# A change to a kernel

A Trainium2 kernel in raw Bass. Each change is traced through the code before it is run; then its result is given, and at the end why.

## The inputs

From the reference program:

~~~python
D_MODEL = 1024
BATCH = 1
SEQ = 512
DEPTH = 2
HEAD_DIM = 64
N_Q_HEADS = 8
N_KV_HEADS = 2
GQA_GROUP = N_Q_HEADS // N_KV_HEADS
WINDOW = 128
ROPE_THETA = 10000.0
RET_HEADS = 4
RET_QK_DIM = 128
RET_V_DIM = 2 * RET_QK_DIM
RET_CHUNK = 128
RET_THETA = 10000.0
D_FF = 4 * D_MODEL
EPS = 1e-6
ATT_Q = N_Q_HEADS * HEAD_DIM
ATT_KV = N_KV_HEADS * HEAD_DIM
RET_QK = RET_HEADS * RET_QK_DIM
RET_V = RET_HEADS * RET_V_DIM
SPLIT_SIZES = (ATT_Q, ATT_KV, ATT_KV, RET_QK, RET_QK, RET_V, RET_V, D_MODEL, D_MODEL)
W_IN = sum(SPLIT_SIZES)
SPLIT_POINTS = tuple(int(v) for v in np.cumsum(SPLIT_SIZES)[:-1])
CHUNK = 64
Q_BLOCK = 128
ATT_HEADS = 8
ATT_HEAD_DIM = 64
IDX_HEADS = 8
IDX_DIM = 64
TOPK_MAX = 256
ROPE_THETA_2 = 500000.0
ROPE_FRACTION_DIV = 4
GLA_HEADS = 4
GLA_DK = 128
GLA_DV = 256
GLA_GATE_RANK = 16
GLA_TAU = 16.0
D_FF_2 = 2816
CONV_WIDTH = 3
LN_EPS = 1e-5
DN_ALPHA = (2.0 * DEPTH) ** 0.25
DN_BETA = (8.0 * DEPTH) ** -0.25
IDXQ_WIDTH = IDX_HEADS * IDX_DIM
def setup_inputs(seed=0):
    out = dict(first_inputs(seed))
    for name, value in second_inputs(seed + 1).items():
        if name != "x":
            out[name + "_2"] = value
    return out
def setup_inputs(seed=0):
    import zlib
    import numpy as np
    out = dict(_drawn_inputs(seed))
    spreads = {}
    factors = {'sinks': 6.766,
     'gla_b_gate_2': 4.4,
     'gla_norm_g_2': 8.0,
     'b_mix_out_2': 2.699,
     'conv_b_2': 6.002}
    for name, (base, spread) in spreads.items():
        noise = np.random.default_rng([zlib.crc32(name.encode()), seed]).standard_normal(out[name].shape)
        drawn = base * np.exp(spread * noise) if base else spread * noise
        out[name] = __import__('jax').numpy.asarray(drawn.astype(out[name].dtype))
    for name, factor in factors.items():
        out[name] = (out[name] * factor).astype(out[name].dtype)
    return out
~~~

## The kernel

This version passes the check below. Parts that the changes do not touch are left out, as marked.

~~~python
from contextlib import ExitStack
import numpy as np
import concourse.bass as bass
from concourse import mybir
F32 = mybir.dt.float32
F32R = mybir.dt.float32r
I32 = mybir.dt.int32
ALU = mybir.AluOpType
ACT = mybir.ActivationFunctionType
AX = mybir.AxisListType.X
P = 128
D = 1024
S = 512
DEPTH = 2
KD = D // P
NB = S // P
# ... lines 17 to 27 left out
GLA_HEADS, GLA_DK, GLA_DV, GLA_RANK, GLA_TAU = 4, 128, 256, 16, 16.0
# ... lines 29 to 41 left out
def _stream(i):
# ... lines 43 to 61 left out
    for l in range(DEPTH):
        w = i["w_in_2"][l]
        aq, ak, av, iq, ik, iw, gq, gk, gv, glr, gr, ga, gb = np.split(
# ... lines 65 to 70 left out
        gvp, grp = _cols(gv), _cols(gr)
        out += [gvp[0]]
        for h in range(GLA_HEADS - 1):
            out += [gvp[h + 1], grp[h]]
        out += [grp[GLA_HEADS - 1]]
# ... lines 76 to 106 left out
CA = dict(ident=0, ones=128, decay=512, xi=1024, zeta=1536, mask=1540)
CB = dict(ident=0, ones=128, later=384, total=512, inv=514)
CW = 1796
# ... lines 110 to 151 left out
    def after(self, *names, own=True):
        need = {}
        for name in names:
            if name is None or (name not in self.marks and not self.marks.get("complete")):
                continue
            who, n = self.marks[name]
            need[who] = max(need.get(who, 0), n)
        if own:
            need[self.name] = self.n
        for who, n in need.items():
            if n > 0:
                self.eng.wait_ge(self.sems[who], n)
    def done(self, instruction, *name):
        instruction.then_inc(self.sem, 1)
        self.n += 1
        if name:
            self.marks[name if len(name) > 1 else name[0]] = (self.name, self.n)
def program(nc, stream, x_in, consts_in, rot_in, vec_in, wgate_in, pos_in, out, marks):
    ctx = ExitStack()
    with ctx:
# ... lines 172 to 189 left out
        CT = sb("ct", [P, CW])
        ROT = sb("rotary", [P, 2, S])
        VEC = sb("vec", [P, 2, VW])
        ST = sb("stats", [P, 108])
        WG = sb("w_gate", [32, S])
        PS = ctx.enter_context(nc.psum_tensor("ps", [P, 8, S], F32))
# ... lines 196 to 221 left out
        def at_b(l):
            n = DEPTH * NPA + NPB * l
            return dict(iq=n, misc=n + 2, q=n + 3, k=n + 5, v=n + 7, ga=n + 9, gq=n + 13, gk=n + 15, wa=n + 16,
                        gv=n + 19, gb=n + 27, wb=n + 31, wo=n + 35, ff=n + 39)
# ... lines 226 to 231 left out
        def _(sp):
# ... lines 233 to 247 left out
        def _(pool):
# ... lines 249 to 279 left out
        def pairs_a(l):
            out = []
            for i in range(16):
                n, j = i // 4, i % 4
                k0, nk = max(n - 1, 0), min(n + 1, 2)
                out.append(dict(nk=nk * P, q=AR[:, j, n * P:(n + 1) * P], k=AR[:, 4, k0 * P:(k0 + nk) * P],
                                v=lambda kb, k0=k0: AR[:, 5, (k0 + kb) * P:(k0 + kb + 1) * P],
                                mask=CT[:, 1796 - nk * P:1796], sink=2 * j,
# ... lines 288 to 290 left out
        def pairs_b(l):
            out = []
            for i in range(16):
                b, j = i // 4, i % 4
                out.append(dict(nk=(b + 1) * P, q=AR[:, j, b * P:(b + 1) * P], k=AR[:, 4 + j, 0:(b + 1) * P],
                                v=lambda kb, j=j: AR[:, 14 + kb, 2 * j * 64:(2 * j + 2) * 64],
                                mask=mask_b(b), sink=None,
                                ready=[("b", l, "roped", 7)] + [("read", "b", l, "av", p, m) for p in range(2) for m in range(2)],
# ... lines 299 to 313 left out
        def run(work, n=1):
            for _ in range(n):
                next(work, None)
# ... lines 317 to 335 left out
        def _(pe):
# ... lines 337 to 350 left out
            def gemm_tiles(n, kt, ms, xh, xl, ready, name, halves=False):
                s = n % 2
                pe.wait_ge(lo_ready, n + 3)
                for m in range(ms):
# ... lines 355 to 365 left out
                    bank_reader[b] = ("read",) + name(m)
# ... lines 367 to 369 left out
            def gemm(*args):
                for _ in gemm_tiles(*args):
                    pass
            def gemm_first(n, kt, ms, xh, xl, ready, name):
# ... lines 374 to 378 left out
                for k in range(kt):
                    T.after(ready(k), own=False)
                    for m in range(ms):
# ... lines 382 to 384 left out
                        if k == kt - 1:
                            T.done(mm, *name(m))
                            bank_reader[banks[m]] = ("read",) + name(m)
                marks[("panel", n)] = marks[name(ms - 1)]
            def gemm_tok(*args):
                for _ in tok_tiles(*args):
                    pass
            def tok_tiles(n, ready, name, halves=False):
                s = n % 2
                pe.wait_ge(lo_ready, n + 3)
                for t in range(NB):
                    if t % 2 == 0:
                        b = next_bank(name(t // 2))
                        T.after(bank_reader[b], own=False)
                    for k in range(KD):
                        if t == 0:
                            T.after(ready(k), own=False)
                        ps = PS[:, b, (t % 2) * 256:(t % 2) * 256 + 256]
                        xh, xl = XH[:, k, t * P:(t + 1) * P], XL[:, k, t * P:(t + 1) * P]
                        wh, wl = WH[:, s, k * 256:(k + 1) * 256], WL[:, s, k * 256:(k + 1) * 256]
                        pe.matmul(ps, xh, wh, start=(k == 0), stop=False)
                        pe.matmul(ps, xl, wh, start=False, stop=False)
                        mm = pe.matmul(ps, xh, wl, start=False, stop=(k == KD - 1))
                    if t % 2:
                        T.done(mm, *name(t // 2))
                        bank_reader[b] = ("read",) + name(t // 2)
                        if t == NB - 1:
                            marks[("panel", n)] = marks[name(1)]
                    if t % 2 or halves:
                        yield
            def tok_pair(n, name, ready, t, l):
                for p in range(2):
                    yield from tok_tiles(n + p, ready, lambda m: (t, l, name, p, m))
            def column_sums(src, kt, bank, ready, after, name):
                T.after(*after, own=False)
                for k in range(kt):
                    T.after(ready(k), own=False)
                    mm = pe.matmul(PS[:, bank, :], CT[:, 128:256], src(k), start=(k == 0), stop=(k == kt - 1))
                    T.done(mm, *name, k)
                marks[name] = marks[name + (kt - 1,)]
            def token_sums(acc, bank, ready, name):
                T.after(ready, bank_reader[bank], own=False)
                for c in range(NB):
                    mm = pe.matmul(PS[:, bank, c:c + 1], acc[:, c * P:(c + 1) * P], CT[:, 128:129], start=True, stop=True)
                T.done(mm, *name)
            def keep_clock(bank, n):
                T.after(bank_reader[bank], own=False)
                for _ in range(2 * n):
                    pe.matmul(PS[:, bank, 0:2 * P], CT[:, 128:256], CT[:, 0:256], start=True, stop=True)
            def spread(bank, ready, name):
                T.after(ready, bank_reader[bank], own=False)
                for c in range(NB):
                    mm = pe.matmul(PS[:, bank, c * P:(c + 1) * P], ST[:, 104 + c:105 + c].broadcast_to([P, P]), CT[:, 0:128],
# ... lines 438 to 446 left out
            def attention(pairs, l, t, fillers):
# ... lines 448 to 455 left out
                def transposes(i):
                    nk = pairs[i]["nk"]
                    T.after((t, l, "p", i), *[(t, l, "pt_read", i - 1)] if i else bank_reader[6:8], own=False)
                    for v in range(2):
                        for c in range(0, nk, P):
                            mm = pe.transpose(PS[:, 6 + v, c:c + P], probs(i, nk)[:, v, c:c + P], CT[:, 0:128])
# ... lines 462 to 473 left out
                run(fillers, pieces(t)[0])
                scores(2)
                for i in range(16):
# ... lines 477 to 479 left out
                    run(fillers, pieces(t)[i + 1])
# ... lines 481 to 483 left out
                for _ in fillers:
                    pass
# ... lines 486 to 492 left out
            def mixer_gemms(l, w, t, gates):
                ring[0] = 4
                for _ in gates:
                    pass
# ... lines 497 to 501 left out
            def ffn(l, t, ff, groups, kt, base_t, base_d, base_h, h_ready, behind_panel=None, behind_tile=None):
# ... lines 503 to 505 left out
                def first_up():
# ... lines 507 to 511 left out
                    for k, j in steps:
                        if j == 0:
                            T.after(h_ready(k), own=False)
# ... lines 515 to 519 left out
                def up(g, s):
                    n = up_panel(ff, g, per)
                    slot = (up_panel(ff, s if isinstance(g, int) else s + 2, per)) % 2
                    for p in range(2):
                        pe.wait_ge(lo_ready, n + p + 3)
                        if isinstance(g, int) and g == 0 and p == 0:
                            if l or t == "b":
                                pe.wait_ge(up_read, base_t)
                            for k in range(KD):
                                T.after(h_ready(k), own=False)
# ... lines 530 to 593 left out
            for l in range(DEPTH):
# ... lines 595 to 598 left out
                h_ready = lambda k: (t, l, "h_lo", k)
                gemm_first(w["q"], KD, 2, XH, XL, h_ready, lambda m: (t, l, "q", m))
                gemm(w["kv"], KD, 2, XH, XL, h_ready, lambda m: (t, l, "q", 4 + m))
                T.after("consts_a", own=False)
                gemm(w["q"] + 2, KD, 2, XH, XL, h_ready, lambda m: (t, l, "q", 2 + m))
                T.after(("read", t, l, "q", 5), bank_reader[6], own=False)
                for n in range(NB):
                    mm = pe.transpose(PS[:, 6, n * P:(n + 1) * P], AR[:, 18, n * P:(n + 1) * P], CT[:, 0:128])
                T.done(mm, t, l, "v_tok")
                def retention_tiles(p, halves=False):
                    return gemm_tiles(w["rq"] + p, KD, 2, XH, XL, h_ready, lambda m: (t, l, "rqk", 2 * p + m), halves)
                for _ in retention_tiles(0):
                    pass
                bank_reader[6] = (t, l, "v_read")
                def fillers():
                    for p in range(1, 4):
                        yield from retention_tiles(p, True)
                    for p in range(4):
                        yield from gemm_tiles(w["ga"] + p, KD, 2, XH, XL, h_ready, lambda m: (t, l, "ga", 2 * p + m), True)
                    yield from tok_tiles(w["rv0"], h_ready, lambda m: (t, l, "rv", 0, m), True)
# ... lines 619 to 624 left out
                def fillers():
                    for h in range(RET_HEADS):
                        yield from gemm_tiles(w["rv"] + 2 * h + 1, KD, 2, XH, XL, h_ready, lambda m: (t, l, "rg", h, m))
                        if h + 1 < RET_HEADS:
                            yield from tok_tiles(w["rv"] + 2 * h + 2, h_ready, lambda m: (t, l, "rv", h + 1, m))
# ... lines 630 to 633 left out
                fill = fillers()
                for h in range(RET_HEADS):
                    q, k, v = AR[:, 6 + h, :], AR[:, 10 + h, :], values_a(h).rearrange("p a (b e) -> p (a b) e", b=2)
                    run(fill)
                    T.after((t, l, "r_out_read", h - 1) if h else (t, l, "s_read", 15), own=False)
                    for c in range(NB):
# ... lines 640 to 642 left out
                    for c in range(NB):
                        mm = pe.transpose(PS[:, 5, c * P:(c + 1) * P], k[:, c * P:(c + 1) * P], CT[:, 0:128])
# ... lines 645 to 647 left out
                    run(fill)
                    T.after((t, l, "kz", h), ("read", t, l, "rv", h, 0), ("read", t, l, "rv", h, 1),
                            (t, l, "state", h - 1, 3) if h else (t, l, "pt_read", 15), own=False)
                    for c in range(NB - 1):
# ... lines 652 to 654 left out
                    run(fill, 2 if h + 1 < RET_HEADS else 1)
                    T.after((t, l, "rs_decayed", h), (t, l, "qx", h), (t, l, "state", h, 3), own=False)
                    for e in range(2):
                        for c in range(NB):
# ... lines 659 to 666 left out
                run(fill)
# ... lines 668 to 680 left out
            for l in range(DEPTH):
                w, t = at_b(l), "b"
                T.after("consts_b", own=False)
                h_ready = lambda k: (t, l, "x_lo", k)
                for i in range(3):
                    (gemm if i else gemm_first)(w["iq"] + i, KD, 2, XH, XL, h_ready, lambda m: (t, l, "q", tiles_b(i)[m]))
                T.after(("read", t, l, "q", 13), bank_reader[6], own=False)
                for n in range(NB):
                    mm = pe.transpose(PS[:, 6, n * P:(n + 1) * P], AR[:, 18, n * P:(n + 1) * P], CT[:, 0:128])
# ... lines 690 to 699 left out
                for i in range(3, 7):
                    work = gemm_tiles(w["iq"] + i, KD, 2, XH, XL, h_ready, lambda m: (t, l, "q", tiles_b(i)[m]))
                    for j in tiles_b(i):
                        run(work)
                        for u in dots_behind(j):
                            dots(u)
                    run(work)
                bank_reader[4] = bank_reader[5] = (t, l, "dots_read", 10)
                bank_reader[6] = bank_reader[7] = (t, l, "dots_read", 11)
                for _ in tok_pair(w["v"], "av", h_ready, t, l):
                    pass
                for p in range(2):
                    gemm(w["ga"] + p, KD, 2, XH, XL, h_ready, lambda m: (t, l, "ga", 2 * p + m))
                def fillers():
                    for p in range(2, 4):
                        yield from gemm_tiles(w["ga"] + p, KD, 2, XH, XL, h_ready, lambda m: (t, l, "ga", 2 * p + m), True)
                    for p in range(2):
                        yield from gemm_tiles(w["gq"] + p, KD, 2, XH, XL, h_ready, lambda m: (t, l, "gq", 2 * p + m), True)
                    yield from tok_tiles(w["gk"], h_ready, lambda m: (t, l, "gk", 0, m), True)
                attention(pairs_b(l), l, t, fillers())
                T.after((t, l, "glr"), ("w_gate", l), own=False)
                for n in range(NB):
                    T.after((t, l, "s_read", 15) if n < 2 else (t, l, "pt_read", 15), own=False)
                    T.done(pe.matmul(PS[:, 4 + n, :], AR[0:32, 13, n * P:(n + 1) * P], WG[:, :],
                                     start=True, stop=True), t, l, "gate", n)
                for p in range(2):
                    (gemm if p else gemm_first)(w["wa"] + p, 4, 4, YH, YL, lambda k: (t, l, "ao_lo", k),
                                                lambda m: (t, l, "wa", 4 * p + m))
                gemm_tok(w["wa"] + 2, h_ready, lambda m: (t, l, "gk", 1, m))
# ... lines 729 to 745 stand in the diff
                    for h in range(GLA_HEADS):
                        if h + 1 < GLA_HEADS:
                            yield from tok_tiles(w["gv"] + 2 * h + 1, h_ready, lambda m: (t, l, "gv", h + 1, m))
                        yield from gemm_tiles(w["gv"] + min(2 * h + 2, 7), KD, 2, XH, XL, h_ready, lambda m: (t, l, "gr", h, m))
                    yield from gates
                def variance(h):
                    column_sums(lambda e: TMP[:, 0, :], 1, 3, lambda e: (t, l, "o_sq_sum", h),
                                [(t, l, "o_ms_read", h - 1) if h else bank_reader[3]], (t, l, "o_ms", h))
# ... lines 754 to 760 stand in the diff
                        if c % 2 == 0:
                            T.after((t, l, "state", h, c - 2) if c else ((t, l, "state", h - 1, 6) if h else bank_reader[2]),
                                    own=False)
                        T.done(pe.matmul(kv_bank(h, c),
                                         AR[hp:hp + 64, 4 + c // 2, h * P:(h + 1) * P],
                                         v[hp:hp + 64, c // 2, :], start=True, stop=True), t, l, "gkv", h, c)
                    kv(0)
                    kv(1)
                    for c in range(8):
                        T.after((t, l, "state", h, c), (t, l, "o_out_read", h - 1) if h and c == 0 else None, own=False)
                        for e in range(2):
                            mm = pe.matmul(PS[:, 6 + e, c * 64:(c + 1) * 64],
                                           AR[:, 12, (c % 2) * 256 + e * P:(c % 2) * 256 + (e + 1) * P],
                                           YSCR[:, KD + 4 + h, c * 64:(c + 1) * 64], start=True, stop=True)
                        T.done(mm, t, l, "g_out", h, c)
                        if c % 2 == 0 and c + 2 < 8:
                            kv(c + 2)
                            kv(c + 3)
                        if c % 2:
                            run(fill)
                        if c == 1 and h:
                            variance(h - 1)
                run(fill, 2)
                variance(GLA_HEADS - 1)
# ... lines 785 to 805 left out
        def _(act):
# ... lines 807 to 826 left out
            def read(name, dst, func=ACT.Copy, *after, **kw):
                A.after(name, *after)
                A.done(act.activation(dst, bank_of(*name), func, **kw), *(("read",) + name))
# ... lines 830 to 840 left out
            def root(sums, n, eps, name, after):
                A.after(*after)
                e = 96 if eps == EPS else 97
                A.done(act.activation(TMP[:, 3, :], sums, ACT.Sqrt, scale=1.0 / n, bias=ST[:, e:e + 1]), *name)
            def attention(pairs, l, t, fillers):
                def exponentials(i):
                    U, c, pr = pairs[i], 8 * (i % 2), probs(i, pairs[i]["nk"])
                    A.after((t, l, "negmax", i))
                    for v in range(2):
                        if v:
                            A.after()
                        A.done(act.activation(pr[:, v, :], pr[:, v, :], ACT.Exp, bias=ST[:, c + 2 + v:c + 3 + v],
                                              scale=-1.0, accum_out=ST[:, c + 4 + v:c + 5 + v]), t, l, "exp", i)
                    if U["sink"] is not None:
                        A.after()
                        A.done(act.activation(ST[:, c + 6:c + 8], ST[:, c + 6:c + 8], ACT.Exp), t, l, "exp", i)
# ... lines 857 to 865 left out
                run(fillers, tiles_in(t, -1))
                for i in range(17):
# ... lines 868 to 873 left out
                    if i < 16:
                        run(fillers, tiles_in(t, i))
# ... lines 876 to 878 left out
                for _ in fillers:
                    pass
            def gate_reads(l, w, t):
                for p in range(4):
                    hi(w["gb"] + p + 1)
                    for m in range(2):
                        j = 2 * p + m
                        free = (t, l, "r_gated", 3, 1) if j >= 6 else (t, l, "r_ms", 3) if j in (2, 3) else (t, l, "r_gated", 2, 1)
                        read((t, l, "gb", j), SB[:, j, :], ACT.Sigmoid, free if t == "a" else None)
                        yield
            def mixer_gemms(l, w, t, gates, squared=iter(())):
                rot = next_rot(l, t)
                if rot is not None:
                    run(gates, 1)
                    if t == "a":
                        const_dma(act, CT[:, 256:CW], consts_in[1, :, 256:CW], "consts_b")
                        run(gates, 2)
                    const_dma(act, AR[:, 12, :].bitcast(I32), pos_in, ("pos", rot))
                for _ in gates:
                    pass
# ... lines 899 to 913 left out
                for p in range(3):
                    hi(w["wo"] + p + 1)
                    if p:
                        run(squared, 2)
                hi_own(t, l, w["ff"])
                run(squared, 2)
# ... lines 920 to 1017 left out
            def warm_root():
                A.after("eps")
                A.done(act.activation(ST[:, 98:99], ST[:, 96:97], ACT.Sqrt))
            def token_root(bank, ready, name):
                A.after(ready)
                A.done(act.activation(ST[:, 100:104], PS[:, bank, 0:NB], ACT.Sqrt, scale=1.0 / D, bias=ST[:, 96:97]), *name)
            def norm(t, l, which, squared, bank, second_panel, to_x=False):
                for _ in squared:
                    pass
                if (t, l, which) == ("a", 0, "n1"):
                    const_dma(act, CT[:, 256:CW], consts_in[0, :, 256:CW], "consts_a")
# ... lines 1029 to 1037 left out
            const_dma(act, CT[:, 0:256], consts_in[0, :, 0:256], "ident_ones")
            const_dma(act, VEC[:, 0, :], vec_in[0], "vec0")
            for l in range(DEPTH):
# ... lines 1041 to 1048 left out
                for m in range(2):
                    read((t, l, "q", m), AR[:, m, :])
                hi(w["kv"] + 1)
                read((t, l, "q", 4), AR[:, 4, :])
                read((t, l, "q", 5), AR[:, 18, :])
                hi(w["q"] + 3)
                for m in range(2, 4):
                    read((t, l, "q", m), AR[:, m, :])
                A.after((t, l, "v_tok"))
                A.done(act.activation(AR[:, 5, :], PS[:, 6, :], ACT.Copy), t, l, "v_read")
                def retention_reads(p):
                    hi(w["rq"] + p + 1)
                    for m in range(2):
                        read((t, l, "rqk", 2 * p + m), AR[:, 6 + 2 * p + m, :])
                        yield
                def filler_reads():
                    for p in range(1, 4):
                        yield from retention_reads(p)
                    for p in range(4):
                        hi(w["ga"] + p + 1)
                        for m in range(2):
                            read((t, l, "ga", 2 * p + m), G[:, 2 * p + m, :], ACT.Sigmoid)
# ... lines 1071 to 1073 left out
                    for m in range(2):
                        read((t, l, "rv", 0, m), values_a(0)[:, m, :])
                        yield
                for _ in retention_reads(0):
                    pass
# ... lines 1079 to 1084 left out
                def rv_reads(h):
                    hi(w["rv"] + 2 * h + 1)
                    for m in range(2):
                        read((t, l, "rv", h, m), values_a(h)[:, m, :], ACT.Copy, (t, l, "ao_lo", 3),
# ... lines 1089 to 1091 left out
                def retention_fill_reads():
                    for h in range(RET_HEADS):
                        hi(w["rv"] + 2 * h + 2)
                        for m in range(2):
                            read((t, l, "rg", h, m), rg_unit(h, m), ACT.Silu,
                                 (t, l, "r_gated", h - 2, m) if h >= 2 else (t, l, "r_out", h - 1, 1) if h else None)
# ... lines 1098 to 1102 left out
                reads = retention_fill_reads()
                for h in range(RET_HEADS + 1):
                    run(reads)
                    if h < RET_HEADS:
                        A.after((t, l, "rkt", h), (t, l, "kv", h - 1) if h else (t, l, "pt", 15))
                        z = CA["zeta"] + h
                        A.done(act.activation(TMP[:, 1, :], PS[:, 5, :], ACT.Copy, scale=CT[:, z:z + 1]), t, l, "kz", h)
                    if h:
                        root(PS[:, 3, :], RET_V, EPS, (t, l, "r_ms_read", h - 1), [(t, l, "r_ms", h - 1), "eps"])
                    run(reads)
                    if h:
                        for e in range(2):
                            i = 2 * (h - 1) + e
                            split_hi(YH[:, i, :], AR[:, 18 + e, :], [(t, l, "r_gated", h - 1, e), (t, l, "wa", 7)],
                                     (t, l, "r_hi", i))
                    if h < RET_HEADS:
                        run(reads, 2 if h + 1 < RET_HEADS else 1)
# ... lines 1120 to 1126 left out
                squared = norm_squares(t, l, "n2", lambda k: ("read", t, l, "wo", k))
                mixer_gemms(l, w, t, gates, squared)
                def stream_hi(k):
                    A.after(("read", t, l, "wo", k), (t, l, "wo", 7))
                    g = VA["g_mlp"] + k
                    A.done(act.activation(XH[:, k, :], X[:, k, :], ACT.Copy, scale=VEC[:, l % 2, g:g + 1]), t, l, "h2_hi", k)
                run(squared)
# ... lines 1134 to 1138 left out
                for _ in squared:
                    pass
# ... lines 1141 to 1150 left out
            for l in range(DEPTH):
# ... lines 1152 to 1158 left out
                for i in range(7):
                    if i:
                        hi(w["iq"] + i + 1)
                    for j in tiles_b(i):
                        read((t, l, "q", j), AR[:, j if j < 13 else 18, :])
# ... lines 1164 to 1166 left out
                def tok_read(name, p, m):
                    u0 = (14 if name == "av" else 4) + 2 * m
                    A.after((t, l, name, p, m))
                    A.done(act.activation(AR[:, u0:u0 + 2, p * 256:(p + 1) * 256],
                                          bank_of(t, l, name, p, m).rearrange("p (a b) -> p a b", a=2), ACT.Copy),
                           "read", t, l, name, p, m)
# ... lines 1173 to 1176 left out
                def gate_a_reads(p):
                    hi(w["ga"] + p + 1)
                    for m in range(2):
                        read((t, l, "ga", 2 * p + m), G[:, 2 * p + m, :], ACT.Sigmoid)
                        yield
                for p in range(2):
                    for _ in gate_a_reads(p):
                        pass
                def filler_reads():
                    for p in range(2, 4):
                        yield from gate_a_reads(p)
                    for p in range(2):
                        hi(w["gq"] + p + 1)
                        for m in range(2):
                            read((t, l, "gq", 2 * p + m), YSCR[:, KD + 4 + 2 * p + m, :])
                            if (p, m) == (1, 1):
                                hi(w["wa"])
                            yield
                    for m in range(2):
                        tok_read("gk", 0, m)
                        yield
                attention(pairs_b(l), l, t, filler_reads())
                hi(w["wa"] + 1)
                for n in range(NB):
                    A.after((t, l, "gate", n))
                    A.done(act.activation(TMP[:, n, :], PS[:, 4 + n, :], ACT.Abs), t, l, "gate_abs", n)
                for n in range(NB):
                    A.after((t, l, "gate_abs", n), own=False)
                    A.done(act.activation(TMP[:, n, :], TMP[:, n, :], ACT.Exp, scale=-1.0), t, l, "gate_exp", n)
                for n in range(NB):
                    A.after((t, l, "gate_exp", n), own=False)
                    A.done(act.activation(TMP[:, n, :], TMP[:, n, :], ACT.Ln, bias=1.0), t, l, "soft", n)
                for p in range(1, 3):
                    hi(w["wa"] + p + 1)
                for m in range(2):
                    tok_read("gk", 1, m)
# ... lines 1213 to 1222 stand in the diff
                    for m in range(2):
                        A.after((t, l, "gv_mean", h, m), (t, l, "g_out", h - 2, 7) if h >= 2 else None)
                        for c in range(2):
                            e, mean = slice(256 * c, 256 * c + 256), 4 * (h % 2) + 2 * m + c
                            A.done(act.activation(AR[:, 14 + 2 * (h % 2) + m, e], bank_of(t, l, "gv", h, m)[:, e],
                                                  ACT.Identity, bias=ST[:, mean:mean + 1]), "read", t, l, "gv", h, m)
                        yield
                gates = gate_reads(l, w, t)
                def filler_reads():
                    for h in range(GLA_HEADS):
                        if h + 1 < GLA_HEADS:
                            yield from gv_reads(h + 1)
# ... lines 1235 to 1241 stand in the diff
                    for e in range(2):
                        A.after((t, l, "o_copied", h, e), (t, l, "kd", 3), (t, l, "o_ms", h - 1) if h else None)
                        A.done(act.activation(TMP[:, e, :], AR[:, 18 + e, :], ACT.Square), t, l, "o_sq", h, e)
                def gla_hi(h):
# ... lines 1246 to 1254 stand in the diff
                    run(reads)
                    if h:
                        root(PS[:, 3, :], GLA_DV, LN_EPS, (t, l, "o_ms_read", h - 1), [(t, l, "o_ms", h - 1), "eps"])
                    run(reads)
                    run(reads)
                    if h:
                        gla_hi(h - 1)
                    if h < GLA_HEADS:
                        for e in range(2):
                            A.after((t, l, "g_out", h, 7), (t, l, "r_lo", 2 * h - 1) if h else None)
                            A.done(act.activation(AR[:, 18 + e, :], PS[:, 6 + e, :], ACT.Copy, scale=GLA_DK ** -0.5),
                                   t, l, "o_copied", h, e)
                        marks[(t, l, "o_out_read", h)] = ("act", A.n)
                        run(reads)
                mixer_gemms(l, w, t, gates)
                for which, gain in (("ln1", VB["ln1_g"]), ("ln2", VB["ln2_g"])):
                    warm_root()
                    for _ in squares(lambda k: X[:, k, :], KD, lambda k: YSCR[:, k, :], lambda k: (t, l, which + "_centered", k),
                            lambda k: None, (t, l, which + "_sq")):
                        pass
                    A.after((t, l, which + "_token_ms"), "eps")
                    A.done(act.activation(ST[:, 100:104], ST[:, 100:104], ACT.Sqrt, scale=1.0 / D, bias=ST[:, 97:98]),
# ... lines 1277 to 1298 left out
        def _(dve):
            V = Steps(dve, "dve", sems["dve"], marks, sems)
            dve.sem_inc(down_added, CREDIT)
            V.done(dve.memset(ST[:, 96:97], EPS))
            V.done(dve.memset(ST[:, 97:98], LN_EPS), "eps")
# ... lines 1304 to 1306 left out
            def rope(x, swap, name, after, part=TMP[:, 2, :]):
                V.after(*after)
                V.done(dve.stream_shuffle(part, x, swap))
                V.after()
                V.done(dve.tensor_tensor(part, part, ROT[:, 1, :], ALU.mult))
# ... lines 1312 to 1314 left out
                V.done(dve.tensor_tensor(x, x, part, ALU.add), *name)
# ... lines 1316 to 1328 left out
            def token_inverse(t, l, which):
                V.after((t, l, which + "_root"))
                V.done(dve.reciprocal(ST[:, 104:108], ST[:, 100:104]), t, l, which + "_inverse")
# ... lines 1332 to 1350 left out
            def attention(pairs, l, t, steps):
                def maxima(i):
# ... lines 1353 to 1355 left out
                    for v in range(2):
                        least = ST[:, 16 + U["sink"] + v:17 + U["sink"] + v] if U["sink"] is not None else -TAKEN
                        V.done(dve.tensor_tensor_reduce(pr[:, v, :], U["mask"], PS[:, 4 + v, 0:nk], -(HD ** -0.5), least,
                                                        ALU.add, ALU.min, ST[:, c + 2 + v:c + 3 + v]), t, l, "s_read", i)
                    marks[(t, l, "negmax", i)] = ("dve", V.n)
                    if U["sink"] is not None:
                        V.after()
                        V.done(dve.tensor_tensor(ST[:, c + 6:c + 8], ST[:, c + 2:c + 4],
                                                 ST[:, 16 + U["sink"]:18 + U["sink"]], ALU.subtract), t, l, "negmax", i)
                def normalise(i):
# ... lines 1366 to 1368 left out
                    if U["sink"] is not None:
                        V.done(dve.tensor_tensor(ST[:, c + 4:c + 6], ST[:, c + 4:c + 6], ST[:, c + 6:c + 8], ALU.add))
                        V.after()
                    V.done(dve.reciprocal(ST[:, c:c + 2], ST[:, c + 4:c + 6]))
                    V.after()
                    V.done(dve.tensor_tensor(pr, pr, ST[:, c:c + 2].unsqueeze(2).broadcast_to([P, 2, nk]), ALU.mult),
# ... lines 1375 to 1377 left out
                for i in range(16):
                    run(steps, rounds(i) if t == "b" else min(i, 1))
# ... lines 1380 to 1385 left out
            def branch_gate(l, t):
                for m in range(8):
                    V.after((t, l, "wa", m), ("read", t, l, "ga", m))
                    V.done(dve.tensor_tensor(G[:, m, :], G[:, m, :], bank_of(t, l, "wa", m), ALU.mult),
                           "read", t, l, "wa", m)
            def angles(l):
# ... lines 1392 to 1395 left out
                V.done(dve.tensor_scalar(angle, angle, CT[:, 514:515], None, ALU.mult))
# ... lines 1397 to 1400 left out
                for part in (6.28125, 2 * np.pi - 6.28125):
                    V.after()
                    V.done(dve.scalar_tensor_tensor(angle, turns, -part, angle, ALU.mult, ALU.add))
                V.after()
                V.done(dve.tensor_scalar(angle, angle, -3.1415925, 3.1415925, ALU.max, ALU.min), "b", l, "angle")
            def rot_tables(l):
                V.after(("b", l, "sines"))
                V.done(dve.tensor_scalar(ROT[:, 1, :], ROT[:, 1, :], CT[:, 515:516], None, ALU.mult))
# ... lines 1409 to 1412 left out
            def mixer_gemms(l, t):
# ... lines 1414 to 1416 left out
                for m in range(8):
                    V.after((t, l, "wb", m), ("read", t, l, "gb", m))
                    V.done(dve.tensor_tensor(SB[:, m, :], SB[:, m, :], bank_of(t, l, "wb", m), ALU.mult),
                           "read", t, l, "wb", m)
# ... lines 1421 to 1427 left out
                for m in range(8):
                    V.after((t, l, "wo", m), (t, l, "x_scaled", m) if t == "b" else None)
                    V.done(dve.tensor_tensor(X[:, m, :], X[:, m, :], bank_of(t, l, "wo", m), ALU.add), "read", t, l, "wo", m)
                    if m >= 2 and (t == "b" or m < 7):
                        run(adding)
# ... lines 1433 to 1438 left out
                for _ in adding:
                    pass
            def ffn(l, t, groups, kt, base_t, base_d, base_h, adding):
# ... lines 1442 to 1489 left out
                def down(gc, gi, i):
                    g = gc + gi * i
                    for m in range(8):
# ... lines 1493 to 1495 left out
                        if gi == 0 and gc == groups - 1 and m >= 2:
                            if t == "b":
                                dve.wait_ge(down_added, CREDIT + base_d + 8 * g + m)
                            run(adding)
# ... lines 1500 to 1511 left out
                for _ in adding:
                    pass
            for l in range(DEPTH):
# ... lines 1515 to 1517 left out
                if l == 0:
                    run(square_sums(t, l, "n1"), KD)
# ... lines 1520 to 1523 left out
                V.done(dve.tensor_scalar(ST[:, 16:24], VEC[:, l % 2, o:o + 8], -1.0, None, ALU.mult))
                for j in (0, 1, 4, 2, 3):
                    rope(AR[:, j, :], SWAP_A, (t, l, "roped", j), [("read", t, l, "q", j), ("rot", l, 0)])
                def retention_ropes():
                    for j in range(8):
                        rope(AR[:, 6 + j, :], SWAP_R, (t, l, "roped", 5 + j), [("read", t, l, "rqk", j), ("rot", l, 1)],
# ... lines 1530 to 1533 left out
                def per_chunk(c0):
                    return CT[:, c0:c0 + P].unsqueeze(1).broadcast_to([P, NB, P])
                def chunks(ap):
                    return ap.rearrange("p (c i) -> p c i", c=NB)
                for h in range(RET_HEADS + 1):
# ... lines 1539 to 1541 left out
                    if h < RET_HEADS:
                        dec, xi = CA["decay"] + h * P, CA["xi"] + h * P
# ... lines 1544 to 1549 left out
                    if h:
                        inverse_root([(t, l, "r_ms_read", h - 1)])
                        for e in range(2):
                            V.after((t, l, "r_copied", h - 1, e))
                            V.done(dve.tensor_tensor(AR[:, 18 + e, :], AR[:, 18 + e, :], TMP[:, 3, :], ALU.mult))
                            V.after(("read", t, l, "rg", h - 1, e))
                            V.done(dve.tensor_tensor(AR[:, 18 + e, :], AR[:, 18 + e, :], rg_unit(h - 1, e), ALU.mult),
                                   t, l, "r_gated", h - 1, e)
# ... lines 1558 to 1575 left out
            for l in range(DEPTH):
                t = "b"
                V.after("vec2" if l == 0 else "vec3")
                def rope_b(j):
                    rope(AR[:, j, :], SWAP_B, (t, l, "roped", j), [("read", t, l, "q", j), (t, l, "rot_tables")],
# ... lines 1581 to 1583 left out
                iw = ST[:, 32:64].rearrange("p (n h) -> p n h", n=NB)
                V.after((t, l, "iw"))
                V.done(dve.tensor_scalar(iw, PS[:, 6, :].rearrange("p (n c) -> p n c", n=NB)[:, :, 32:40], 8 ** -0.5, None,
# ... lines 1587 to 1596 left out
                def weigh(i):
                    b = 1 + i // 4
                    sc = mask_b(b)
                    for u in (2 * i, 2 * i + 1):
# ... lines 1601 to 1603 left out
                        wcol = ST[:, 32 + 8 * b + h:33 + 8 * b + h]
# ... lines 1605 to 1615 left out
                def top_k():
                    for b in range(1, NB):
                        sc, other, best = mask_b(b), AR[:, 12, 0:(b + 1) * P], ST[:, 24:32]
                        for r in range(TOPK // 8):
                            src, dst = (sc, other) if r % 2 == 0 else (other, sc)
                            V.after((t, l, "dots", 11))
                            V.done(dve.max(best, src))
                            V.after()
                            V.done(dve.match_replace(dst, best, src, TAKEN))
                            if r == TOPK // 8 - 1:
                                V.after()
                                V.done(dve.tensor_scalar(sc, sc, TAKEN, NEG, ALU.not_equal, ALU.mult), t, l, "mask", b)
                            yield
                selection = top_k()
                run(selection, 2 * (TOPK // 8))
                attention(pairs_b(l), l, t, selection)
                for n in range(NB):
                    V.after((t, l, "soft", n), (t, l, "ao_hi", 3))
                    V.done(dve.scalar_tensor_tensor(AR[:, 8 + n, :], PS[:, 4 + n, :], 0.0, TMP[:, n, :],
                                                    ALU.min, ALU.subtract), t, l, "la", n)
                branch_gate(l, t)
                for n in range(NB):
                    V.after((t, l, "decay_read", n), *[("read", t, l, "gk", p, n // 2) for p in range(2)])
                    V.done(dve.tensor_tensor(AR[:, 4 + n, :], AR[:, 4 + n, :], TMP[:, n, :], ALU.mult), t, l, "kd", n)
# ... lines 1640 to 1646 stand in the diff
                    else:
                        V.done(dve.scalar_tensor_tensor(new, old, ST[:, 64 + 8 * h + c:65 + 8 * h + c], ps,
                                                        ALU.mult, ALU.add), t, l, "state", h, c)
                def value_mean(h, m):
                    mean = ST[:, 4 * (h % 2) + 2 * m:4 * (h % 2) + 2 * m + 2]
                    V.after((t, l, "gv", h, m), ("read", t, l, "gv", h - 2, m) if h >= 2 else None)
                    V.done(dve.tensor_reduce(mean, bank_of(t, l, "gv", h, m).rearrange("p (c e) -> p c e", c=2), AX, ALU.add))
                    V.after()
                    V.done(dve.tensor_scalar(mean, mean, -1.0 / GLA_DV, None, ALU.mult), t, l, "gv_mean", h, m)
                def gate(h):
                    for e in range(2):
                        g = VB["gla_g"] + 2 * h + e
                        V.after((t, l, "o_sq", h, e))
                        V.done(dve.scalar_tensor_tensor(AR[:, 18 + e, :], AR[:, 18 + e, :], VEC[:, l % 2, g:g + 1],
                                                        TMP[:, 3, :], ALU.mult, ALU.mult))
                        V.after(("read", t, l, "gr", h, e))
                        V.done(dve.tensor_tensor(AR[:, 18 + e, :], AR[:, 18 + e, :], AR[:, 8 + 2 * (h % 2) + e, :], ALU.mult),
# ... lines 1664 to 1669 stand in the diff
                            state(h, c)
                    if h:
                        V.after((t, l, "o_sq", h - 1, 0), (t, l, "o_sq", h - 1, 1))
                        V.done(dve.tensor_tensor(TMP[:, 0, :], TMP[:, 0, :], TMP[:, 1, :], ALU.add), t, l, "o_sq_sum", h - 1)
# ... lines 1674 to 1680 stand in the diff
                    if h < GLA_HEADS:
                        state(h, 4)
                        state(h, 5)
                    if h + 1 < GLA_HEADS:
                        value_mean(h + 1, 1)
                    if h:
                        gate(h - 1)
                    if h < GLA_HEADS:
                        state(h, 6)
                        state(h, 7)
                    if h:
                        for e in range(2):
                            i = 2 * (h - 1) + e
                            lo(YL[:, i, :], AR[:, 18 + e, :], YH[:, i, :], [(t, l, "r_hi", i)], (t, l, "r_lo", i))
                mixer_gemms(l, t)
                for which in ("ln1", "ln2"):
                    if which == "ln2":
                        ffn(l, t, FF2_GROUPS, 2, *bases(t, l), x_sums(t, l, "ln2"))
                    for k in range(KD):
                        V.after((t, l, which + "_mean"), own=False)
                        V.done(dve.scalar_tensor_tensor(X[:, k, :], PS[:, 4, :], -1.0 / D, X[:, k, :], ALU.mult, ALU.add),
                               t, l, which + "_centered", k)
                    for c in range(NB):
                        V.after((t, l, which + "_ms"), own=False)
                        V.done(dve.tensor_tensor_reduce(TMP[:, 3, c * P:(c + 1) * P], CT[:, 0:128],
                                                        PS[:, 5, c * P:(c + 1) * P], 1.0, 0.0, ALU.mult, ALU.add,
                                                        ST[:, 100 + c:101 + c]), t, l, which + "_token_ms")
                    token_inverse(t, l, which)
                    for k in range(KD + 1):
                        if k < KD:
                            V.after((t, l, which + "_sq", k), (t, l, which + "_spread"), own=False)
                            g = (VB["ln1_g"] if which == "ln1" else VB["ln2_g"]) + k
                            V.done(dve.scalar_tensor_tensor(X[:, k, :], X[:, k, :], VEC[:, l % 2, g:g + 1], PS[:, 7, :],
                                                            ALU.mult, ALU.mult), t, l, which + "_scaled", k)
                        j = k - 1
                        if k and (which == "ln1" or l + 1 < DEPTH):
                            b = (VB["ln1_b"] if which == "ln1" else VB["ln2_b"]) + j
# ... lines 1718 to 1722 left out
def kernel(**inputs):
# ... lines 1724 to 1736 left out
    def build(marks):
        nc = bacc.Bacc("TRN2", target_bir_lowering=False, num_devices=1)
        args = [nc.dram_tensor(n, a.shape, mybir.dt.from_np(a.dtype), kind="ExternalInput").ap() for n, a in arrays.items()]
        args.append(nc.dram_tensor("y_t", (D, S), F32, kind="ExternalOutput").ap())
# ... lines 1741 to 1748 left out
~~~

## The check

Each version is built for the chip and then run in the instruction-level simulator with its race detector on. The run must end, and the outputs must be finite and agree with the reference within bounds. A version can fail by a data race, a semaphore race, a deadlock, NaN or inf, wrong values, a read of memory that it has not written, or a refusal by the build. The simulator fills memory that was never written with NaN and refuses most reads of bytes that still belong to an earlier tile.

## Change 1, to the kernel above

~~~diff
--- before.py
+++ after.py
@@ -729,17 +729,25 @@
                 def decay(n):
                     T.done(pe.matmul(PS[:, decay_bank(n), :], CT[:, 384:512], AR[:, 8 + n, :], start=True, stop=True),
                            t, l, "decay", n)
+                def totals(part):
+                    for h in range(2 * part, 2 * part + 2):
+                        for n in range(NB):
+                            mm = pe.matmul(PS[:, 6, h * 8 + 2 * n:h * 8 + 2 * n + 2], AR[:, 8 + n, h * P:(h + 1) * P],
+                                           CT[:, 512:514], start=True, stop=True)
+                    T.done(mm, t, l, "totals", part)
                 T.after((t, l, "la", 3), own=False)
-                for n in range(NB - 1):
+                for n in range(2):
                     decay(n)
-                for h in range(GLA_HEADS):
-                    for n in range(NB):
-                        mm = pe.matmul(PS[:, 6, h * 8 + 2 * n:h * 8 + 2 * n + 2], AR[:, 8 + n, h * P:(h + 1) * P],
-                                       CT[:, 512:514], start=True, stop=True)
-                T.done(mm, t, l, "totals")
+                totals(0)
+                decay(2)
                 T.after((t, l, "decay_read", 0), own=False)
                 decay(3)
-                gemm_tok(w["gv"], h_ready, lambda m: (t, l, "gv", 0, m))
+                first_values = tok_tiles(w["gv"], h_ready, lambda m: (t, l, "gv", 0, m))
+                run(first_values)
+                T.after((t, l, "totals_read", 0), own=False)
+                totals(1)
+                for _ in first_values:
+                    pass
                 ring[0] = 2
                 gates = gate_tiles(l, w, t)
                 def fillers():
@@ -754,7 +762,9 @@
                 fill = fillers()
                 for h in range(GLA_HEADS):
                     v = AR[:, 14 + 2 * (h % 2):16 + 2 * (h % 2), :].rearrange("p a (b e) -> p (a b) e", b=2)
-                    T.after(("read", t, l, "gv", h, 0), ("read", t, l, "gv", h, 1), (t, l, "totals_read"),
+                    if h == 0:
+                        run(fill)
+                    T.after(("read", t, l, "gv", h, 0), ("read", t, l, "gv", h, 1), (t, l, "totals_read", 1),
                             (t, l, "kd", 3), own=False)
                     def kv(c):
                         hp = 64 * (c % 2)
@@ -1213,10 +1223,14 @@
                 def decay_read(n):
                     A.after((t, l, "decay", n), (t, l, "la", 3))
                     A.done(act.activation(TMP[:, n, :], PS[:, decay_bank(n), :], ACT.Exp), t, l, "decay_read", n)
-                for n in range(NB - 1):
-                    decay_read(n)
-                A.after((t, l, "totals"))
-                A.done(act.activation(ST[:, 64:96], PS[:, 6, 0:32], ACT.Exp), t, l, "totals_read")
+                def totals_read(part):
+                    c = 16 * part
+                    A.after((t, l, "totals", part))
+                    A.done(act.activation(ST[:, 64 + c:80 + c], PS[:, 6, c:c + 16], ACT.Exp), t, l, "totals_read", part)
+                decay_read(0)
+                decay_read(1)
+                totals_read(0)
+                decay_read(2)
                 decay_read(3)
                 def gv_reads(h):
                     hi(w["gv"] + max(2 * h, 1))
@@ -1235,7 +1249,7 @@
                         hi(w["gv"] + min(2 * h + 3, 8))
                         for m in range(2):
                             read((t, l, "gr", h, m), AR[:, 8 + 2 * (h % 2) + m, :], ACT.Silu,
-                                 (t, l, "r_gated", h - 2, m) if h >= 2 else (t, l, "totals"))
+                                 (t, l, "r_gated", h - 2, m) if h >= 2 else (t, l, "totals", 1))
                             yield
                     yield from gates
                 def gla_squares(h):
@@ -1246,9 +1260,13 @@
                     for e in range(2):
                         split_hi(YH[:, 2 * h + e, :], AR[:, 18 + e, :], [(t, l, "r_gated", h, e), (t, l, "wa", 7)],
                                  (t, l, "r_hi", 2 * h + e))
-                for _ in gv_reads(0):
+                values = gv_reads(0)
+                run(values)
+                totals_read(1)
+                for _ in values:
                     pass
                 reads = filler_reads()
+                run(reads)
                 for h in range(GLA_HEADS + 1):
                     if h:
                         gla_squares(h - 1)
@@ -1640,7 +1658,7 @@
                 def state(h, c):
                     ps = kv_bank(h, c)
                     new, old = AR[:, 12, (c % 2) * 256:(c % 2) * 256 + 256], AR[:, 12, ((c + 1) % 2) * 256:((c + 1) % 2) * 256 + 256]
-                    V.after((t, l, "gkv", h, c | 1), (t, l, "totals_read"),
+                    V.after((t, l, "gkv", h, c | 1), (t, l, "totals_read", 1),
                             (t, l, "g_out", h, c - 2) if c >= 2 else ((t, l, "g_out", h - 1, c + 6) if h else None))
                     if c == 0:
                         V.done(dve.tensor_copy(new, ps), t, l, "state", h, c)
@@ -1664,6 +1682,7 @@
                                t, l, "r_gated", h, e)
                 value_mean(0, 0)
                 value_mean(0, 1)
+                value_mean(1, 0)
                 for h in range(GLA_HEADS + 1):
                     for c in range(2):
                         if h < GLA_HEADS:
@@ -1674,7 +1693,7 @@
                     for c in range(2, 4):
                         if h < GLA_HEADS:
                             state(h, c)
-                    if h + 1 < GLA_HEADS:
+                    if 0 < h < GLA_HEADS - 1:
                         value_mean(h + 1, 0)
                     if h:
                         inverse_root([(t, l, "o_ms_read", h - 1)])
~~~

### Trace

1. Hunks in order.
   - PE, 729: `totals` is split into parts. Part 0 writes PS bank 6 columns 0:16 and part 1 writes 16:32. Decay order becomes 0, 1, totals(0), 2, 3. `gemm_tok` for `gv` head 0 is opened, with totals(1) between its two tiles.
   - PE, 754: one `run(fill)` before head 0; the wait becomes `totals_read, 1`.
   - ACT, 1213: `totals_read(part)` writes ST 64:80 or 80:96; the order matches PE.
   - ACT, 1235: the first `gr` reads wait for `totals, 1`.
   - ACT, 1246: `totals_read(1)` sits between the two reads of `gv_reads(0)`, and one `run(reads)` is added before the head loop.
   - DVE, 1640: the state wait is renamed.
   - DVE, 1664: `value_mean(1, 0)` is hoisted before the head loop.
   - DVE, 1674: the in-loop `value_mean(h + 1, 0)` runs only for h = 1 and 2.

2. Totals columns. Part 0 covers h = 0, 1, so `h * 8 + 2 * n` spans 0 to 14, each two wide: columns 0:16. Part 1 spans 16:32. ACT reads `PS[:, 6, c:c + 16]` with c = 0 or 16 into `ST[:, 64 + c:80 + c]`. State reads `64 + 8 * h + c`, so h = 3, c = 7 gives 95. All 32 columns are written under the two names.

3. Does totals(1) write bank 6 while ACT reads its columns 0:16? The Trainium skill's PSUM page says engine pairs collide by bank and quadrant, not by address. `T.after((t, l, "totals_read", 0), own=False)` precedes totals(1), and `A.after((t, l, "totals", 1))` precedes the second read. The bank is handed over both ways. The matmuls use `start=True` on completed columns with nothing accumulating, and the page says clearing bits leaves data intact. That access closes.

4. Does PE get stuck between the two head 0 value tiles? Its wait for totals_read 0 needs ACT past decay_read 0, 1 only; those decays and totals(0) are issued earlier. ACT then passes decay_read 2 and 3. It reads gv(0,0), which needs DVE `gv_mean` (0,0), and DVE needs only that tile. ACT then waits for totals(1), already ordered on PE before gv(0,1). No cycle. The body of `decay_bank` is left out; decay(3) still waits for decay_read 0 as printed.

5. Are AR 8 to 11 overwritten by a `gr` read before totals(1) reads them? The read waits for `(t, l, "totals", 1)`, the last matmul of the later part. PE completes matmuls in program order by the skill's TensorE page, and decay(3) was issued before it. Closed. The state and g_out writes to bank 6 follow `totals_read, 1` through the state's wait.

6. Hoisted `value_mean(1, 0)`. It writes ST 4:6, whereas head 0 uses ST 0:4. It waits for tile gv(1,0), which PE now issues in `if h == 0: run(fill)`, before kv(0). DVE thus waits for a tile ahead of any state on PE. ACT's matching read comes from the new `run(reads)`. For h = 1 there is no `g_out` wait and no old reader of that slot. This first trip is consistent.

7. Fill sequence, by hand. `fillers()` on PE and `filler_reads()` on ACT produce the same order: 0 gv(1,0), 1 gv(1,1), 2 gr(0,0), 3 gr(0,1), 4 gv(2,0), 5 gv(2,1), 6 gr(1,0), 7 gr(1,1), 8 gv(3,0), and so on. Each `yield` follows one tile or read. On PE, the new run takes item 0 and c = 1, 3, 5, 7 of head 0 take items 1, 2, 3, 4. Item 4 is issued after g_out(0,7), so the tile for gv(2,0) does get queued.

8. ACT trips. The new run takes item 0. Iteration h = 0 has three `run(reads)` before the copies: items 1, 2, 3. After `o_copied` (0, e) comes a fourth `run(reads)`: item 4, gv(2,0). Before the change this fourth run took gr(0,1), and gv(2,0) came in iteration 1 after the squares. Now the read of gv(2,0) precedes `gla_squares(0)`, which opens iteration h = 1.

9. What does that read wait for? `A.after((t, l, "gv_mean", h, m), (t, l, "g_out", h - 2, 7) if h >= 2 else None)` with h = 2, m = 0: gv_mean(2,0) and g_out(0,7). The second is met by PE. The first is marked by DVE `value_mean(2, 0)`. Is that call ahead of anything that needs ACT's later work?

10. DVE trips. Before the loop: means (0,0), (0,1), (1,0). Iteration 0: states 0 to 3, no in-loop m = 0 mean because `0 < h` fails, states 4, 5, `value_mean(1, 1)`, states 6, 7. Iteration 1: states (1,0), (1,1), then
    `V.after((t, l, "o_sq", h - 1, 0), (t, l, "o_sq", h - 1, 1))`
    for head 0, then states (1,2), (1,3), and only then `value_mean(2, 0)`. The wait for `o_sq` (0, e) lies in front of the mean on the same engine stream.

11. Who raises `o_sq` (0, e)? Only `gla_squares(0)` on ACT, in iteration 1, after the run of step 8. So ACT waits for gv_mean(2,0) before issuing o_sq(0), while DVE waits for o_sq(0) before issuing gv_mean(2,0). The Trainium skill's TensorE page calls ACT and DVE strict FIFO, so neither later instruction can pass the wait.

12. Can the wait be weaker than it looks? `after` skips a name only when it is absent and marks are not complete. In the completed build `self.marks[name]` gives DVE's count at the mean, later than its o_sq wait, and `wait_ge` needs that full count. The order is fixed by Python loops, so every schedule reaches the same cycle. Had item 4 somehow passed, item 5, gv(2,1), would meet another: it comes before `root` gives `o_ms_read` 0, while `value_mean(2, 1)` follows `inverse_root([(t, l, "o_ms_read", h - 1)])`.

13. Remaining places. The condition `0 < h < GLA_HEADS - 1` supplies (2,0) and (3,0) once each, so no mean is missing; only its position relative to ACT's reads is behind. PE tile item 5 reuses a bank in a ring of two and needs item 3's read, which precedes the stuck read, so PE adds no earlier stop.

14. Weighing: the split totals are ordered in both directions, and no earlier fault shows. The cycle between ACT's read of gv(2,0) and DVE's `o_sq_sum` for head 0 is certain in the first layer of the second block. The forecast is a deadlock.

Verdict before the run: it deadlocks (chance of passing: 3 in 100).

### Result

The version deadlocked.

~~~text
DeadlockException: Deadlock detected!
simulate(): machine quiescent with 35 timeline(s) still parked — deadlock:
  Core 0: DVE waits for ACT, ACT waits for DVE.
  The program has branches, so an instruction said to be still to come may never run.
  Core 0: DVE is stuck at I-22410 (EventSemaphore, just before kernel.py:1692): act_done (Sem114) is 580 and must be >= 584. ACT I-17624 (Activation, kernel.
~~~

## Trying a fix

Steps 8 to 11 found this fault. DVE's wait for `act_done` 584 is `o_sq` (0, 1); 580 ends `o_copied` (0, 1), and 581 and 582 are item 4's two reads. The repair must put item 4 after `gla_squares(0)`, which also covers item 5 from step 12.

~~~diff
--- before.py
+++ after.py
@@ -1284,5 +1284,6 @@
                                    t, l, "o_copied", h, e)
                         marks[(t, l, "o_out_read", h)] = ("act", A.n)
-                        run(reads)
+                        if h:
+                            run(reads)
                 mixer_gemms(l, w, t, gates)
                 for which, gain in (("ln1", VB["ln1_g"]), ("ln2", VB["ln2_g"])):
~~~

ACT still takes item 0 before the loop and items 1 to 3 in iteration 0; item 4 now follows both squares, and item 5 follows `root`. Later iterations take four items as before the change. PE stays one item ahead: item 6 at head 1, c = 3 needs only item 4's read, whose mean needs `g_out` (1, 1). The trips close by hand; left-out `next_bank` and `hi` bodies, and races hidden by the stop, remain the risk. Chance of passing: 88 in 100.

The patched version passed the check.

The pass confirms the cure: ACT takes item 4 after `gla_squares(0)`. It does not prove the hoisted `value_mean(1, 0)` or the `totals` split alone; the patched version was not run on a chip. Fillers from item 4 on return to the ACT place that they had before the change; items 0 to 3 keep the one that change 1 gave them.

"580 ends `o_copied` (0, 1)" guesses at left-out `hi`. Item 6 "needs only item 4's read" omits `lo_ready`; iteration 4 takes three items, not "four". "The repair must" is too strong: issuing `value_mean(2, 0)` ahead of DVE's `o_sq` wait and `value_mean(2, 1)` ahead of `inverse_root` could also break both cycles.

## Why change 1 failed

Each engine's wait must have its mark raised without anything queued behind that wait. The rule comes from the code's waits together with the Trainium skill's TensorE page, which calls ACT and DVE strict FIFO. Before the change, ACT's iteration 0 ended with gr(0,1), so gv(2,0) came behind the squares. The skill's hang guide lists unsatisfiable semaphore waits as a cause of hangs, so a chip would hang too (not run).

The trace in hindsight. The forecast was right, and steps 8 to 11 decided it. Step 5 is loose in one place: of the two it names, only `g_out` writes bank 6, while DVE's `state` writes `AR[:, 12, ...]`; PE's own wait for `totals_read, 1` in each head also stands before `g_out`. Step 4's "DVE needs only that tile" is too short: the `kd` steps in front of `value_mean(0, 0)` need decay_read 0 to 3, which ACT issues before its gv(0,0) read, so no cycle follows. Step 6's "no old reader" passes over the attention, whose `v` takes in AR 16 and 17; PE issues that attention before tile gv(1,0), for which the read waits through `gv_mean`.

The result agrees with step 12, whose question was ACT's wait on DVE: the message says that ACT waits for DVE. Step 12's second cycle, over gv(2,1) and `o_ms_read` 0, was never reached in the failing run. The patched version lacks it, because ACT there reads gv(2,1) after `root`.

Step 7's PE yields partly rest on the left-out body of `gemm_tiles`, step 13's bank reuse on the left-out `next_bank`, and step 4 leaves `decay_bank` unseen. The deciding ACT and DVE order is printed.

To carry over. When an extra `run` shifts a filler generator on one engine, list which item now falls on each side of every other operation in its loop. Then check that the producing engine issues each needed item before any wait on those later operations.
